# Fast feed-forward up-projection: one 512-column matmul for the high and low input halves in two products per tile, with the folding and reordering this needs

A Trainium2 kernel in raw Bass, reviewed for correctness before it was run.

## The reference

~~~python
import math
import jax, jax.numpy as jnp
from jax import lax
import numpy as np
D_MODEL = 1024
BATCH = 1
SEQ = 512
DEPTH = 2
CHUNK = 64
Q_BLOCK = 128
EPS = 1e-6
D_PLE = 256
D_FF = 2816
A_HEADS = 8
A_KV_HEADS = 2
A_HEAD_DIM = 64
A_WINDOW = 128
A_WINDOW_CHUNKS = A_WINDOW // CHUNK
S5_CH = 256
S5_GROUP = 16
S5_GROUPS = S5_CH // S5_GROUP
S5_STATE = 64
C_HEADS = 8
C_HEAD_DIM = 64
C_Q_RANK = 256
C_KV_RANK = 128
IDX_HEADS = 4
IDX_DIM = 64
TOPK_MAX = 256
D_HEADS = 4
D_HEAD_DIM = 64
EV_WIDTHS = (A_HEADS * A_HEAD_DIM, A_KV_HEADS * A_HEAD_DIM, A_KV_HEADS * A_HEAD_DIM, S5_CH)
EV_IN = A_HEADS * A_HEAD_DIM + 2 * A_KV_HEADS * A_HEAD_DIM + S5_CH
EV_OUT = A_HEADS * A_HEAD_DIM + S5_CH
OD_WIDTHS = (C_Q_RANK, C_KV_RANK, IDX_DIM, IDX_HEADS,
             2 * D_HEADS * D_HEAD_DIM, 2 * D_HEADS * D_HEAD_DIM, 2 * D_HEADS * D_HEAD_DIM)
OD_IN = C_Q_RANK + C_KV_RANK + IDX_DIM + IDX_HEADS + 6 * D_HEADS * D_HEAD_DIM
OD_OUT = C_HEADS * C_HEAD_DIM + 2 * D_HEADS * D_HEAD_DIM
kernel_name = 'hybrid_streaming_encoder'
def rms_norm(x, g):
    xf = x.astype(jnp.float32)
    y = xf * lax.rsqrt(jnp.mean(xf * xf, axis=-1, keepdims=True) + EPS)
    return (y * g.astype(jnp.float32)).astype(x.dtype)
def swiglu(h, w_gate, w_up, w_down):
    return (jax.nn.silu(h @ w_gate) * (h @ w_up)) @ w_down
def split_cols(z, widths):
    out, start = [], 0
    for w in widths:
        out.append(z[..., start:start + w])
        start += w
    return out
def to_blocks(a):
    b, t = a.shape[:2]
    return jnp.moveaxis(a.reshape(b, t // Q_BLOCK, Q_BLOCK, *a.shape[2:]), 1, 0)
def from_blocks(a):
    nb, b, qb = a.shape[:3]
    return jnp.moveaxis(a, 0, 1).reshape(b, nb * qb, *a.shape[3:])
def sliding_window_sink_attention(q, k, v, sinks):
    b, t = q.shape[:2]
    nc = t // CHUNK
    g = A_HEADS // A_KV_HEADS
    qc = q.reshape(b, nc, CHUNK, A_KV_HEADS, g, A_HEAD_DIM)
    kc = k.reshape(b, nc, CHUNK, A_KV_HEADS, A_HEAD_DIM)
    vc = v.reshape(b, nc, CHUNK, A_KV_HEADS, A_HEAD_DIM)
    def band(a):
        parts = [jnp.pad(a, ((0, 0), (j, 0), (0, 0), (0, 0), (0, 0)))[:, :nc]
                 for j in range(A_WINDOW_CHUNKS - 1, -1, -1)]
        return jnp.concatenate(parts, axis=2)
    kb, vb = band(kc), band(vc)
    s = jnp.einsum('bnqkgd,bnskd->bnkgqs', qc, kb).astype(jnp.float32) * (A_HEAD_DIM ** -0.5)
    src_chunk = (jnp.arange(nc)[:, None] - (A_WINDOW_CHUNKS - 1)
                 + jnp.arange(A_WINDOW_CHUNKS * CHUNK)[None, :] // CHUNK)
    valid = (src_chunk >= 0)[None, :, None, None, None, :]
    s = jnp.where(valid, s, -jnp.inf)
    sink = sinks.astype(jnp.float32).reshape(1, 1, A_KV_HEADS, g, 1, 1)
    m = jnp.maximum(jnp.max(s, axis=-1, keepdims=True), sink)
    e = jnp.exp(s - m)
    pr = e / (jnp.sum(e, axis=-1, keepdims=True) + jnp.exp(sink - m))
    o = jnp.einsum('bnkgqs,bnskd->bnqkgd', pr.astype(v.dtype), vb)
    return o.reshape(b, t, A_HEADS * A_HEAD_DIM)
def _complex_linear_combine(earlier, later):
    a1r, a1i, b1r, b1i = earlier
    a2r, a2i, b2r, b2i = later
    return (a1r * a2r - a1i * a2i, a1r * a2i + a1i * a2r,
            a2r * b1r - a2i * b1i + b2r, a2r * b1i + a2i * b1r + b2i)
def s5_mixer(u, lam_re, lam_im, log_dt, b_re, b_im, c_re, c_im, d_skip, w_glu):
    f32 = jnp.float32
    bsz, t = u.shape[:2]
    uf = u.astype(f32).reshape(bsz, t, S5_GROUPS, S5_GROUP)
    lr, li = lam_re.astype(f32), lam_im.astype(f32)
    dt = jnp.exp(log_dt.astype(f32))[:, None]
    mag = jnp.exp(lr * dt)
    ar, ai = mag * jnp.cos(li * dt), mag * jnp.sin(li * dt)
    den = lr * lr + li * li
    zr = ((ar - 1.0) * lr + ai * li) / den
    zi = (ai * lr - (ar - 1.0) * li) / den
    br, bi = b_re.astype(f32), b_im.astype(f32)
    bbr = zr[..., None] * br - zi[..., None] * bi
    bbi = zr[..., None] * bi + zi[..., None] * br
    xr = jnp.einsum('btgp,gnp->btgn', uf, bbr)
    xi = jnp.einsum('btgp,gnp->btgn', uf, bbi)
    shape = (1, t, S5_GROUPS, S5_STATE)
    elems = (jnp.broadcast_to(ar, shape), jnp.broadcast_to(ai, shape), xr, xi)
    _, _, sr, si = lax.associative_scan(_complex_linear_combine, elems, axis=1)
    y = (jnp.einsum('btgn,gpn->btgp', sr, c_re.astype(f32))
         - jnp.einsum('btgn,gpn->btgp', si, c_im.astype(f32))
         + d_skip.astype(f32) * uf)
    y = jax.nn.gelu(y.reshape(bsz, t, S5_CH))
    y = y * jax.nn.sigmoid(y @ w_glu.astype(f32))
    return y.astype(u.dtype)
def dsa_mixer(c_q, c_kv, k_idx, w_idx, q_norm, kv_norm, w_uq, w_uk, w_uv, w_qidx):
    f32 = jnp.float32
    b, t = c_q.shape[:2]
    topk = min(TOPK_MAX, t // 4)
    cq = rms_norm(c_q, q_norm)
    ckv = rms_norm(c_kv, kv_norm)
    q = (cq @ w_uq).reshape(b, t, C_HEADS, C_HEAD_DIM)
    q_lat = jnp.einsum('bthd,rhd->bthr', q, w_uk)
    q_idx = (cq @ w_qidx).reshape(b, t, IDX_HEADS, IDX_DIM)
    w_h = w_idx * (IDX_HEADS ** -0.5)
    key_pos = jnp.arange(t)
    def block(args):
        qi, ql, wh, blk = args
        pos = blk * Q_BLOCK + jnp.arange(Q_BLOCK)
        limit = (pos // CHUNK + 1) * CHUNK
        visible = key_pos[None, :] < limit[:, None]
        score = jnp.einsum('bqhd,bsd->bqhs', qi, k_idx).astype(f32) * (IDX_DIM ** -0.5)
        score = jnp.einsum('bqhs,bqh->bqs', jax.nn.relu(score), wh.astype(f32))
        score = jnp.where(visible[None], score, -jnp.inf)
        _, idx = lax.top_k(score, topk)
        sel_ok = idx < limit[None, :, None]
        c_sel = jax.vmap(lambda c, i: c[i])(ckv, idx)
        s = jnp.einsum('bqhr,bqkr->bqhk', ql, c_sel).astype(f32) * (C_HEAD_DIM ** -0.5)
        s = jnp.where(sel_ok[:, :, None, :], s, -jnp.inf)
        pr = jax.nn.softmax(s, axis=-1).astype(c_sel.dtype)
        ctx = jnp.einsum('bqhk,bqkr->bqhr', pr, c_sel)
        return jnp.einsum('bqhr,rhd->bqhd', ctx, w_uv)
    nb = t // Q_BLOCK
    out = lax.map(block, (to_blocks(q_idx), to_blocks(q_lat), to_blocks(w_h), jnp.arange(nb)))
    return from_blocks(out).reshape(b, t, C_HEADS * C_HEAD_DIM)
def diff_attention(q, k, v, lam_q1, lam_k1, lam_q2, lam_k2, head_norm, lam_init):
    f32 = jnp.float32
    b, t = q.shape[:2]
    lam = (jnp.exp(jnp.sum(lam_q1.astype(f32) * lam_k1.astype(f32)))
           - jnp.exp(jnp.sum(lam_q2.astype(f32) * lam_k2.astype(f32))) + lam_init)
    key_pos = jnp.arange(t)
    def block(args):
        qb, blk = args
        pos = blk * Q_BLOCK + jnp.arange(Q_BLOCK)
        visible = key_pos[None, :] < ((pos // CHUNK + 1) * CHUNK)[:, None]
        s = jnp.einsum('bqhjd,bshjd->bhjqs', qb, k).astype(f32) * (D_HEAD_DIM ** -0.5)
        a = jax.nn.softmax(jnp.where(visible, s, -jnp.inf), axis=-1)
        attn = a[:, :, 0] - lam * a[:, :, 1]
        return jnp.einsum('bhqs,bshe->bqhe', attn.astype(v.dtype), v)
    nb = t // Q_BLOCK
    o = from_blocks(lax.map(block, (to_blocks(q), jnp.arange(nb))))
    o = rms_norm(o, head_norm) * (1.0 - lam_init)
    return o.reshape(b, t, D_HEADS * 2 * D_HEAD_DIM)
def setup_inputs(seed: int = 0) -> dict:
    key = jax.random.key(seed)
    ks = iter(jax.random.split(key, 40))
    n_ev = (DEPTH + 1) // 2
    n_od = DEPTH // 2
    G, N, P = S5_GROUPS, S5_STATE, S5_GROUP
    def nrm(shape, scale):
        return jax.random.normal(next(ks), shape, jnp.float32) * scale
    def gain(shape):
        return 1.0 + nrm(shape, 0.02)
    x = nrm((BATCH, SEQ, D_MODEL), 1.0)
    p = nrm((DEPTH, BATCH, SEQ, D_PLE), 1.0)
    norms = gain((DEPTH, 4, D_MODEL))
    ffn_w_gate = nrm((DEPTH, 2, D_MODEL, D_FF), D_MODEL ** -0.5)
    ffn_w_up = nrm((DEPTH, 2, D_MODEL, D_FF), D_MODEL ** -0.5)
    ffn_w_down = nrm((DEPTH, 2, D_FF, D_MODEL), D_FF ** -0.5)
    ple_w_gate = nrm((DEPTH, D_MODEL, D_MODEL), D_MODEL ** -0.5)
    ple_w_proj = nrm((DEPTH, D_PLE, D_MODEL), D_PLE ** -0.5)
    ev_w_in = nrm((n_ev, D_MODEL, EV_IN), D_MODEL ** -0.5)
    ev_w_out = nrm((n_ev, EV_OUT, D_MODEL), EV_OUT ** -0.5)
    a_sinks = nrm((n_ev, A_HEADS), 0.5)
    s5_lam_re = -0.5 + nrm((n_ev, G, N), 0.01)
    s5_lam_im = (jnp.broadcast_to(math.pi * jnp.arange(N, dtype=jnp.float32), (n_ev, G, N))
                 + nrm((n_ev, G, N), 0.01))
    s5_log_dt = jax.random.uniform(next(ks), (n_ev, G), jnp.float32, math.log(1e-3), math.log(1e-1))
    s5_b_re = nrm((n_ev, G, N, P), P ** -0.5)
    s5_b_im = nrm((n_ev, G, N, P), P ** -0.5)
    s5_c_re = nrm((n_ev, G, P, N), (2 * N) ** -0.5)
    s5_c_im = nrm((n_ev, G, P, N), (2 * N) ** -0.5)
    s5_d = nrm((n_ev, G, P), 1.0)
    s5_w_glu = nrm((n_ev, S5_CH, S5_CH), S5_CH ** -0.5)
    od_w_in = nrm((n_od, D_MODEL, OD_IN), D_MODEL ** -0.5)
    od_w_out = nrm((n_od, OD_OUT, D_MODEL), OD_OUT ** -0.5)
    c_q_norm = gain((n_od, C_Q_RANK))
    c_kv_norm = gain((n_od, C_KV_RANK))
    c_w_uq = nrm((n_od, C_Q_RANK, C_HEADS * C_HEAD_DIM), C_Q_RANK ** -0.5)
    c_w_uk = nrm((n_od, C_KV_RANK, C_HEADS, C_HEAD_DIM), C_KV_RANK ** -0.5)
    c_w_uv = nrm((n_od, C_KV_RANK, C_HEADS, C_HEAD_DIM), C_KV_RANK ** -0.5)
    c_w_qidx = nrm((n_od, C_Q_RANK, IDX_HEADS * IDX_DIM), C_Q_RANK ** -0.5)
    d_lam_q1 = nrm((n_od, D_HEAD_DIM), 0.1)
    d_lam_k1 = nrm((n_od, D_HEAD_DIM), 0.1)
    d_lam_q2 = nrm((n_od, D_HEAD_DIM), 0.1)
    d_lam_k2 = nrm((n_od, D_HEAD_DIM), 0.1)
    d_head_norm = gain((n_od, 2 * D_HEAD_DIM))
    final_norm = gain((D_MODEL,))
    return {'x': x, 'p': p, 'norms': norms, 'ffn_w_gate': ffn_w_gate, 'ffn_w_up': ffn_w_up,
            'ffn_w_down': ffn_w_down, 'ple_w_gate': ple_w_gate, 'ple_w_proj': ple_w_proj,
            'ev_w_in': ev_w_in, 'ev_w_out': ev_w_out, 'a_sinks': a_sinks,
            's5_lam_re': s5_lam_re, 's5_lam_im': s5_lam_im, 's5_log_dt': s5_log_dt,
            's5_b_re': s5_b_re, 's5_b_im': s5_b_im, 's5_c_re': s5_c_re, 's5_c_im': s5_c_im,
            's5_d': s5_d, 's5_w_glu': s5_w_glu, 'od_w_in': od_w_in, 'od_w_out': od_w_out,
            'c_q_norm': c_q_norm, 'c_kv_norm': c_kv_norm, 'c_w_uq': c_w_uq, 'c_w_uk': c_w_uk,
            'c_w_uv': c_w_uv, 'c_w_qidx': c_w_qidx, 'd_lam_q1': d_lam_q1, 'd_lam_k1': d_lam_k1,
            'd_lam_q2': d_lam_q2, 'd_lam_k2': d_lam_k2, 'd_head_norm': d_head_norm,
            'final_norm': final_norm}
def reference(x, p, norms, ffn_w_gate, ffn_w_up, ffn_w_down, ple_w_gate, ple_w_proj,
              ev_w_in, ev_w_out, a_sinks, s5_lam_re, s5_lam_im, s5_log_dt, s5_b_re, s5_b_im,
              s5_c_re, s5_c_im, s5_d, s5_w_glu, od_w_in, od_w_out, c_q_norm, c_kv_norm,
              c_w_uq, c_w_uk, c_w_uv, c_w_qidx, d_lam_q1, d_lam_k1, d_lam_q2, d_lam_k2,
              d_head_norm, final_norm):
    b, t, _ = x.shape
    h = x
    for i in range(DEPTH):
        j = i // 2
        h = h + 0.5 * swiglu(rms_norm(h, norms[i, 0]), ffn_w_gate[i, 0], ffn_w_up[i, 0], ffn_w_down[i, 0])
        hn = rms_norm(h, norms[i, 1])
        if i % 2 == 0:
            zq, zk, zv, zu = split_cols(hn @ ev_w_in[j], EV_WIDTHS)
            o_a = sliding_window_sink_attention(
                zq.reshape(b, t, A_HEADS, A_HEAD_DIM),
                zk.reshape(b, t, A_KV_HEADS, A_HEAD_DIM),
                zv.reshape(b, t, A_KV_HEADS, A_HEAD_DIM), a_sinks[j])
            o_b = s5_mixer(zu, s5_lam_re[j], s5_lam_im[j], s5_log_dt[j], s5_b_re[j], s5_b_im[j],
                           s5_c_re[j], s5_c_im[j], s5_d[j], s5_w_glu[j])
            mix = jnp.concatenate([o_a, o_b], axis=-1) @ ev_w_out[j]
        else:
            cq, ckv, kidx, widx, dq, dk, dv = split_cols(hn @ od_w_in[j], OD_WIDTHS)
            o_c = dsa_mixer(cq, ckv, kidx, widx, c_q_norm[j], c_kv_norm[j], c_w_uq[j],
                            c_w_uk[j], c_w_uv[j], c_w_qidx[j])
            lam_init = 0.8 - 0.6 * math.exp(-0.3 * i)
            o_d = diff_attention(
                dq.reshape(b, t, D_HEADS, 2, D_HEAD_DIM),
                dk.reshape(b, t, D_HEADS, 2, D_HEAD_DIM),
                dv.reshape(b, t, D_HEADS, 2 * D_HEAD_DIM),
                d_lam_q1[j], d_lam_k1[j], d_lam_q2[j], d_lam_k2[j], d_head_norm[j], lam_init)
            mix = jnp.concatenate([o_c, o_d], axis=-1) @ od_w_out[j]
        h = h + mix
        h = h + 0.5 * swiglu(rms_norm(h, norms[i, 2]), ffn_w_gate[i, 1], ffn_w_up[i, 1], ffn_w_down[i, 1])
        gate = jax.nn.sigmoid(rms_norm(h, norms[i, 3]) @ ple_w_gate[i])
        h = h + gate * (p[i] @ ple_w_proj[i])
    return rms_norm(h, final_norm)
_drawn_inputs = setup_inputs
def setup_inputs(seed=0):
    import zlib
    import numpy as np
    out = dict(_drawn_inputs(seed))
    spreads = {}
    factors = {'a_sinks': 8.0,
     's5_lam_re': 8.0,
     's5_lam_im': 2.698,
     's5_log_dt': 2.872,
     's5_b_re': 3.719,
     's5_b_im': 3.673,
     's5_c_re': 3.687,
     's5_c_im': 3.732,
     'c_q_norm': 7.604,
     'c_kv_norm': 8.0,
     'd_lam_q1': 5.243,
     'd_lam_q2': 8.0,
     'd_head_norm': 8.0,
     'final_norm': 2.837}
    for name, (base, spread) in spreads.items():
        noise = np.random.default_rng([zlib.crc32(name.encode()), seed]).standard_normal(out[name].shape)
        drawn = base * np.exp(spread * noise) if base else spread * noise
        out[name] = __import__('jax').numpy.asarray(drawn.astype(out[name].dtype))
    for name, factor in factors.items():
        out[name] = (out[name] * factor).astype(out[name].dtype)
    return out
~~~

## The kernel before

This version passed the check below.

Parts that the change does not touch are left out, as marked.

~~~python
from contextlib import ExitStack
import math
import concourse.bass as bass
from concourse import mybir
F32 = mybir.dt.float32
F32R = mybir.dt.float32r
I32 = mybir.dt.int32
ACT = mybir.ActivationFunctionType
ALU = mybir.AluOpType
AX_X = mybir.AxisListType.X
MULT, ADD, SUB = ALU.mult, ALU.add, ALU.subtract
P = 128
D = 1024
T = 512
FF = 2816
KD = D // P
NF = FF // P
BLOCKS = 8
SLOTS = 4
AHEAD = 2
EPS = 1e-6
GROUP = 4
QB = 128
NQ = T // QB
CH = 64
HD = 64
SCALE = HD ** -0.5
HEADS = 8
MASKED = -1e30
LOWEST = -3e38
KEEP = 128
PLE_K = 2
LAM_INIT = 0.8 - 0.6 * math.exp(-0.3)
NORMS = 9
# ... lines 35 to 39 left out
FFN_UP, FFN_DOWN = 2 * NF, NF
PLAINS = (6, 6, 6, 6)
PLAIN_BANKS = ((0, 1), (2, 3), (5, 6), (0, 1), (2, 3), (0, 1))
SQUARED = (2, 6)
FAST_BEFORE = tuple(sum(NF - p for p in PLAINS[:f]) for f in range(4))
HALF = T // 2
KH = KD // 2
EV_IN, EV_OUT, OD_IN, OD_OUT = 8, 6, 16, 8
PLE_ORDER = ("P0", "G0", "G1", "G2", "G3", "G4", "P1", "G5", "G6", "G7")
LENGTHS = (FFN_UP + FFN_DOWN, EV_IN, EV_OUT, FFN_UP + FFN_DOWN, len(PLE_ORDER),
           FFN_UP + FFN_DOWN, OD_IN, OD_OUT, FFN_UP + FFN_DOWN, len(PLE_ORDER))
STARTS = tuple(sum(LENGTHS[:i]) for i in range(len(LENGTHS) + 1))
CHUNKS = STARTS[-1]
TWO_PI = (6.28125, 0.0019340515, 1.2556659e-06)
LN2 = (0.693359375, -2.12194440e-04)
ROUND = 1.5 * 2.0 ** 23
IDX = 4
CHOOSING = tuple(m for m in range(NQ) if (m + 1) * QB > KEEP)
ROUNDS = KEEP // 8
OD_IN_ORDER = (0, 1, 2, 3) + tuple(4 * kind + i for i in range(4) for kind in (1, 2, 3))
OD_OUT_ORDER = ((0, 2), (0, 3), (1, 2), (1, 3), (0, 0), (0, 1), (1, 0), (1, 1))
D_UNITS = 4 * NQ
UNITS = D_UNITS + NQ * HEADS // 2
GROUPS = UNITS + 3
Z_GROUPS = 12
C_PREP = tuple([(kind, i) for i in range(4) for kind in ("q", "k")] + [("v", i) for i in range(4)])
C_PREP_AT = {12: (0, 1), 13: (2, 3), 14: (4, 5), 15: (6, 7), 16: (8,), 18: (9,), 20: (10,), 22: (11,)}
D_TURNS = {24: (0, 1), 26: (2, 3)}
C_HIGH = {23: 0, 27: 1, 31: 2}
D_TILES = {29: 0, 30: 1, 31: 2, 32: 3, 33: 4}
LAST_TILES = (5, 6, 7)
SELECTS = {4: 1, 6: 1, 7: 5, 8: 5, 9: 4, 10: 4, 11: 4, 12: 3, 13: 4, 14: 1}
GROUP_SELECTS = {12: 2, 13: 2, 14: 2, 15: 2, 16: 2, 17: 2, 18: 1, 19: 1, 20: 1, 21: 1, 22: 1, 23: 1, 24: 1,
                 25: 1, 26: 1, 27: 1}
STEPS = ROUNDS + 2
DVE_AHEAD = 6
# ... lines 76 to 85 left out
def keys_of(u):
    kind, a, b = unit_of(u)
    return ((b if kind == "d" else a) + 1) * QB
def chunk_at(place):
    if STARTS[6] <= place < STARTS[7]:
        return STARTS[6] + OD_IN_ORDER[place - STARTS[6]]
    if STARTS[7] <= place < STARTS[8]:
        group, m = OD_OUT_ORDER[place - STARTS[7]]
        return STARTS[7] + group * (OD_OUT // 2) + m
    return place
def encoder(nc, A, out):
    with ExitStack() as ctx:
        def sb(name, shape, dt=F32):
            where = nc.sbuf_base
            return ctx.enter_context(nc.sbuf_tensor(name, shape, dt)), where
        def sem(name):
            return ctx.enter_context(nc.semaphore(name))
        h, _ = sb("h", [P, KD, T])
        x_hi, at_x = sb("x_hi", [P, KD, T], F32R)
        x_lo, at_x_lo = sb("x_lo", [P, KD, T], F32R)
        act_hi, at_hi = sb("act_hi", [P, NF * T], F32R)
        act_lo, at_lo = sb("act_lo", [P, NF * T], F32R)
        raw, _ = sb("raw", [P, SLOTS, BLOCKS, P])
        w_hi, _ = sb("w_hi", [P, SLOTS, BLOCKS, P], F32R)
        w_lo, _ = sb("w_lo", [P, SLOTS, BLOCKS, P], F32R)
        t1, at_t1 = sb("t1", [P, 2, T])
        t2, at_t2 = sb("t2", [P, 2, T])
        square, at_square = sb("square", [P, 2, T])
        std, at_std = sb("std", [P, T])
        sumsq, at_sumsq = sb("sumsq", [P, T])
        rstd, _ = sb("rstd", [P, T])
        ident, _ = sb("ident", [P, P])
        ones, _ = sb("ones", [P, P])
        minus, _ = sb("minus", [P, 1])
        gains, _ = sb("gains", [P, NORMS, KD])
        eps, _ = sb("eps", [P, 1])
        s5_par, _ = sb("s5_par", [P, 3, S5_J])
        sc, _ = sb("sc", [P, 40, S5_J])
# ... lines 124 to 225 left out
        ps = ctx.enter_context(nc.psum_tensor("ps", [P, 8, T], F32))
        scratch_u = nc.dram_tensor("scratch_u", [S5_G * S5_P, S5_L, S5_C], F32).ap()
        scratch_y = nc.dram_tensor("scratch_y", [S5_G * S5_P, S5_L, S5_C], F32).ap()
# ... lines 229 to 244 left out
        rstd_ready = sem("rstd_ready")
        tile_done = sem("tile_done")
        z_ready = sem("z_ready")
        p_loaded = sem("p_loaded")
        p_hi_ready = sem("p_hi_ready")
        p_ready = sem("p_ready")
        ple_scaled = sem("ple_scaled")
        ple_gate = sem("ple_gate")
        ple_term = sem("ple_term")
        x_free = sem("x_free")
        stored = sem("stored")
        out_ready = sem("out_ready")
        end = {n: sem(f"end_{n}") for n in ("square", "sums", "std", "rstd", "diag", "spread",
                                            "copied", "gained", "out")}
        ffn_sems = {n: sem(f"ffn_{n}") for n in (
            "gate_scaled", "silu_done", "up_scaled", "prod_done", "act_hi_ready", "act_ready")}
        fast = {n: sem(f"fast_{n}") for n in (
            "x_gained", "x_normed", "x_sums", "x_hi", "x_ready", "w_sums", "t_hi",
            "t_ready", "product", "copied")}
        tab = sem("tab")
        tab_act = sem("tab_act")
        tab_pe = sem("tab_pe")
        tab_taps = sem("tab_taps")
        tab_zero = sem("tab_zero")
        tab_c = sem("tab_c")
        tab_moved = sem("tab_moved")
        tab_in = sem("tab_in")
        glu_loaded = sem("glu_loaded")
        pads_ready = sem("pads_ready")
        u_moved = sem("u_moved")
        u_sorted = sem("u_sorted")
        y_moved = sem("y_moved")
        s5 = {n: sem(f"s5_{n}") for n in ("x_done", "step", "state_ready", "y_done", "y_copied",
                                          "skip_done", "gelu_done", "glu_done", "gate_ready",
                                          "prod_done", "hi_ready", "lo_ready")}
        ev = {n: sem(f"ev_{n}") for n in ("v_turned", "v_ready", "scores", "max", "bias", "exp",
                                          "sink_exp", "recip", "normed", "turned",
# ... lines 282 to 294 left out
        def split_hi(act, first, j, i=0):
# ... lines 296 to 299 left out
            if not isinstance(i, int) or first + 4 * i + j >= SLOTS:
                act.wait_ge(chunk_used, i * 4 + (first + j - SLOTS + 1))
            act.activation(w_hi[:, slot], raw[:, slot], ACT.Copy).then_inc(hi_ready, 1)
        def split_lo(dve, first, j, i=0):
            if isinstance(i, int) and first + 4 * i + j >= CHUNKS:
# ... lines 305 to 307 left out
            dve.tensor_tensor(w_lo[:, slot], raw[:, slot], w_hi[:, slot].bitcast(F32), SUB)\
               .then_inc(split_ready, 1)
        def counted(each, f, i, b, n):
            return i * (2 * each) + (each * (b - PLAINS[f] + FAST_BEFORE[f]) + n)
        def halves_of(first, b):
# ... lines 313 to 315 left out
            return {"own": slice(turn, turn + 2), "B11": turn, "B21": turn + 1,
                    "T13": slice((turn + 2), (turn + 4)), "T1": turn + 2, "T3": turn + 3,
                    "T24": slice(t2, t4 + 1, t4 - t2), "T2": t2, "T4": t4,
                    "B22": (turn + 7) % (2 * SLOTS)}
        def banks_of(b):
            return ((5, 6, 7), (0, 1, 2))[b % 2]
        def quarter(a, o):
            rows = slice(0, KH) if o == 4 else slice(KH, KD)
            return a[:, rows, slice(HALF, T) if o == 6 else slice(0, HALF)]
# ... lines 325 to 328 left out
        AFTER = 8
        POOL_OUT = 2
# ... lines 331 to 352 left out
        def ffn_up_dve(dve, f, n, first):
# ... lines 354 to 356 left out
            def gate(t):
                dve.wait_ge(chunk_used, first + 2 * t + 1)
                dve.tensor_tensor(t1[:, t % 2], ps[:, PLAIN_BANKS[t][0]], rstd[:], MULT)\
                   .then_inc(s["gate_scaled"], 1)
            def up(t):
                dve.wait_ge(chunk_used, first + 2 * t + 2)
                dve.tensor_tensor(t2[:, t % 2], ps[:, PLAIN_BANKS[t][1]], rstd[:], MULT)\
                   .then_inc(s["up_scaled"], 1)
            def plain_product(t):
                dve.wait_ge(s["up_scaled"], t + 1 + NF * f)
                dve.wait_ge(s["silu_done"], t + 1 + NF * f)
                dve.tensor_tensor(act_f[:, t * T:(t + 1) * T], t2[:, t % 2], t1[:, t % 2], MULT)\
                   .then_inc(s["prod_done"], 1)
            def normalised(pair):
                rows = slice(2 * pair, 2 * pair + 2)
                dve.wait_ge(fast["x_gained"], KD * f + 2 * pair + 2)
                dve.tensor_tensor(xn[:, rows], xn[:, rows],
                                  rstd[:].unsqueeze(1).to_broadcast([P, 2, T]), MULT)\
                   .then_inc(fast["x_normed"], 1)
            def weight_sums(i, b):
# ... lines 377 to 380 left out
                dve.tensor_tensor(w_sum[:, 0:2], own[:, 0:4:3],
                                  own[:, 2].unsqueeze(1).to_broadcast([P, 2, T]), ADD)\
                   .then_inc(fast["w_sums"], 1)
                dve.wait_ge(fast["w_sums"], counted(3, f, i, b, 1))
                dve.tensor_tensor(w_sum[:, 2], w_sum[:, 0], own[:, 3], ADD)\
                   .then_inc(fast["w_sums"], 1)
                dve.wait_ge(fast["w_sums"], counted(3, f, i, b, 2))
                dve.tensor_tensor(w_sum[:, 3], w_sum[:, 2], own[:, 1], ADD)\
                   .then_inc(fast["w_sums"], 1)
            def sums_lo(i, b, which):
                at = halves_of(first, b)[("T24", "T13")[which]]
                src = w_sum[:, 2:4] if which == 0 else w_sum[:, 0:2]
                turned = isinstance(i, int) and 2 * i + b < plain + 2
                dve.wait_ge(fast["t_hi"], counted(2, f, i, b, 2 - which if turned else 1 + which))
                dve.tensor_tensor(wf_lo[:, at], src, wf_hi[:, at].bitcast(F32), SUB)\
                   .then_inc(fast["t_ready"], 1)
            def own_lo(i, b, which):
                slot = slot_of(first, 2 * b)
                at = halves_of(first, b)[("own", "B22")[which]]
                src = raw_half[:, 2 * slot:2 * slot + 2] if which == 0 else raw_half[:, 2 * slot + 3]
                dve.wait_ge(hi_ready, i * 4 + (first + 2 * b + which + 1))
                dve.tensor_tensor(wf_lo[:, at], src, wf_hi[:, at].bitcast(F32), SUB)\
                   .then_inc(split_ready, 1)
            def gate_left(i, b):
                dve.wait_ge(fast["product"], counted(5, f, i, b, 4))
                dve.wait_ge(fast["copied"], counted(4, f, i, b, 1))
                dve.tensor_tensor(t1[:, b % 2, 0:HALF], ps[:, banks_of(b)[1], 0:HALF],
                                  part_sum[:, 0, HALF:], ADD).then_inc(s["gate_scaled"], 1)
            def up_right(i, b):
                dve.wait_ge(fast["copied"], counted(4, f, i, b, 4))
                dve.tensor_tensor(t2[:, b % 2, HALF:], part_sum[:, 3, HALF:], part_sum[:, 1, HALF:],
                                  ADD)
            def up_left(i, b):
                dve.wait_ge(chunk_used, i * 4 + (first + 2 * b + 1))
                dve.tensor_tensor(t2[:, b % 2, 0:HALF], ps[:, banks_of(b)[2], 0:HALF],
                                  part_sum[:, 2, HALF:], ADD).then_inc(s["up_scaled"], 1)
            def product(i, b):
                dve.wait_ge(s["up_scaled"], i * 2 + (b + 1) + NF * f)
                dve.wait_ge(s["silu_done"], i * 2 + (b + 1) + NF * f)
                dve.scalar_tensor_tensor(out=act_f[:, bass.ds((i * 2 + b) * T, T)],
                                         in0=t2[:, b % 2], scalar=-1.0, in1=t1[:, b % 2],
                                         op0=MULT, op1=MULT).then_inc(s["prod_done"], 1)
            def residual_sums():
                done = 4 * f
                right, left = slice(HALF, T), slice(0, HALF)
                upper, lower = slice(0, KH), slice(KH, KD)
# ... lines 427 to 429 left out
                dve.tensor_tensor(x_sum[:, 2], xn[:, upper, left], xn[:, upper, right], SUB)\
                   .then_inc(fast["x_sums"], 1)
                dve.wait_ge(fast["x_sums"], done + 1)
                dve.scalar_tensor_tensor(out=x_sum[:, 1], in0=x_sum[:, 0], scalar=-1.0,
                                         in1=xn[:, upper, left], op0=MULT, op1=SUB)\
                   .then_inc(fast["x_sums"], 1)
                dve.wait_ge(fast["x_sums"], done + 3)
                dve.scalar_tensor_tensor(out=x_sum[:, 3], in0=x_sum[:, 1], scalar=-1.0,
                                         in1=xn[:, lower, left], op0=MULT, op1=SUB)\
                   .then_inc(fast["x_sums"], 1)
            def residual_lo(o):
                dve.wait_ge(fast["x_hi"], 7 * f + o + 1)
                if o < 4:
                    dst, src, hi = xs_lo[:, o], x_sum[:, o], xs_hi[:, o]
                elif o == 4:
                    dst, src, hi = corner_lo[:], quarter(xn, o), corner_hi[:]
                else:
                    dst, src, hi = (quarter(a, o) for a in (x_lo, xn, x_hi))
                dve.tensor_tensor(dst, src, hi.bitcast(F32), SUB).then_inc(fast["x_ready"], 1)
            def opening_tile():
                weight_sums(pair, 1)
                gate_left(pair, 0)
                own_lo(pair, 1, 0)
                sums_lo(pair, 1, 1)
                up_right(pair, 0)
                sums_lo(pair, 1, 0)
                own_lo(pair, 1, 1)
                up_left(pair, 0)
                product(pair, 0)
            def fast_tile(i, b):
                weight_sums(i, b + 1)
                sums_lo(i, b + 1, 0)
                gate_left(i, b)
                own_lo(i, b + 1, 0)
                up_right(i, b)
                sums_lo(i, b + 1, 1)
                own_lo(i, b + 1, 1)
                up_left(i, b)
                product(i, b)
            def last_tile(i, b):
                act_low(dve, f, 0)
                act_low(dve, f, 1)
                gate_left(i, b)
                split_lo(dve, first, FFN_UP)
                up_right(i, b)
                split_lo(dve, first, FFN_UP + 1)
                up_left(i, b)
                product(i, b)
            def passage_of_six():
                split_lo(dve, first, 2)
                split_lo(dve, first, 3)
                if n != 4:
                    split_lo(dve, first, 4)
                if n == 0:
                    split_lo(dve, first, 5)
                reciprocal_root(dve, n)
                gate(0)
                up(0)
                normalised(0)
                normalised(1)
                if n == 4:
                    split_lo(dve, first, 4)
                if n:
                    split_lo(dve, first, 5)
                plain_product(0)
                normalised(2)
# ... lines 496 to 578 left out
        def down_dve(dve, n, first, steps, q, scale, after=None, early={}, beside=(), split=0, f=None):
            def update(k):
# ... lines 581 to 583 left out
                else:
                    dve.wait_ge(chunk_used, first + steps * (group + 1))
                dve.scalar_tensor_tensor(out=h[:, k], in0=ps[:, (4, 0)[group] + d], scalar=scale,
                                         in1=h[:, k], op0=MULT, op1=ADD).then_inc(h_ready, 1)
# ... lines 588 to 611 left out
        def embedding_lo(dve, layer):
            dve.wait_ge(p_hi_ready, layer + 1)
            dve.tensor_tensor(p_lo[:], p_raw[:], p_hi[:].bitcast(F32), SUB).then_inc(p_ready, 1)
        def ple_dve(dve, layer, n, first, last=False):
            def finish_halves(k):
                for half in range(2):
                    cols = slice(half * T // 2, (half + 1) * T // 2)
                    dve.wait_ge(ple_gate, KD * layer + k + 1 + half)
                    dve.tensor_tensor(t2[:, k % 2, cols], ps[:, 4 + k % GROUP, cols],
                                      t1[:, k % 2, cols], MULT).then_inc(ple_term, 1)
                    dve.wait_ge(ple_term, KD * layer + k + 1 + half)
                    dve.tensor_tensor(h[:, k, cols], h[:, k, cols], t2[:, k % 2, cols], ADD)\
# ... lines 624 to 630 left out
            for j, what in enumerate(PLE_ORDER):
                if what != "G1":
                    split_lo(dve, first, AHEAD + j)
                if what[0] == "G":
# ... lines 635 to 638 left out
                    if k == KD - 1 and n + 1 < NORMS - 1:
                        for tile in range(KD - 2):
                            gained_lo(dve, n + 1, tile)
                    dve.wait_ge(chunk_used, first + j + 1)
                    if k >= GROUP:
                        dve.wait_ge(chunk_used, first + PLE_ORDER.index("P1") + 1)
                    if last and k == KD - 1:
                        for half in range(2):
                            cols = slice(half * T // 2, (half + 1) * T // 2)
                            dve.tensor_tensor(t1[:, k % 2, cols], ps[:, k % GROUP, cols],
                                              rstd[:, cols], MULT).then_inc(ple_scaled, 1)
                        finish_halves(k)
                        continue
# ... lines 652 to 656 left out
            if n + 1 < NORMS - 1:
                gained_lo(dve, n + 1, KD - 1)
        def scale_tile(dve, n, first, j, bank, dsts):
            dve.wait_ge(chunk_used, first + j + 1)
            for dst, rows in dsts:
                last = dve.tensor_tensor(dst, ps[rows, bank], rstd[rows], MULT)
# ... lines 663 to 754 left out
        AR, AI, UR, UI, DEN, ZR, ZI, TA, TB = range(20, 29)
        SINKS = 36
        LAM = 30
        TAB = {}
        def row(r, n=1):
            return sc[:, r:r + n]
        FULL = [P, S5_J, S5_P]
# ... lines 762 to 1277 left out
        def sum_squares(pool, n, between=None):
            done = sums_before(n)
            for k in range(KD - 1 if n == NORMS - 1 else KD):
# ... lines 1281 to 1290 left out
                else:
                    pool.tensor_tensor(square[:, k % 2], h[:, k], h[:, k], MULT)\
                        .then_inc(sum_step, 1)
                    done += 1
                    pool.wait_ge(sum_step, done)
                pool.tensor_tensor(sumsq[:], sumsq[:], square[:, k % 2], ADD).then_inc(sum_step, 1)
                done += 1
                pool.wait_ge(sum_step, done)
        def s5_loads(pool):
            pool.wait_ge(chunk_used, STARTS[0] + FFN_UP)
            for dst, name in ((b_re, "s5_b_re"), (b_im, "s5_b_im"), (c0_re, "s5_c_re"),
                              (c0_im, "s5_c_im")):
                pool.dma_start(dst[:], A[name]).then_inc(tab_in, 16)
        def placed_zero(pool):
            pool.wait_ge(chunk_used, STARTS[0] + FFN_UP + NF // 2 + 6)
            pool.memset(placed[:], 0.0).then_inc(tab_zero, 1)
        def ev_pool(pool):
# ... lines 1308 to 1311 left out
            for m in range(NQ):
                if m == 2:
                    pool.wait_ge(chunk_used, STARTS[2])
                    pool.dma_start(w_glu[:], A["w_glu"]).then_inc(glu_loaded, 16)
                pool.wait_ge(ev["recip"], m + 1)
# ... lines 1317 to 1319 left out
        def load_embedding(pool, layer, segment):
            pool.wait_ge(chunk_used, STARTS[segment + 1] - NF // 2 + 3)
            pool.dma_start(p_raw[:], A["pT"][layer].rearrange("(k p) t -> p k t", p=P))\
                .then_inc(p_loaded, 16)
        def od_pool(pool):
            pool.wait_ge(chunk_used, STARTS[6])
            for dst, name in ((w_qidx, "w_qidx"), (w_uq, "w_uq"), (w_uk, "w_uk"), (w_uv, "w_uv"),
                              (lam_vec, "lam_vec")):
# ... lines 1328 to 1361 left out
        def _(pool):
# ... lines 1363 to 1371 left out
            sum_squares(pool, 1, placed_zero)
            pool.wait_ge(chunk_used, STARTS[1])
            ev_pool(pool)
            sum_squares(pool, 2)
# ... lines 1376 to 1384 left out
            for k in range(POOL_OUT):
                pool.tensor_scalar(result[:, k], h[:, k], gains[:, 8, k:k + 1], None, MULT)\
                    .then_inc(end["gained"], 1)
            pool.wait_ge(end["copied"], 1)
            pool.wait_ge(end["gained"], POOL_OUT)
            for k in range(POOL_OUT):
# ... lines 1391 to 1403 left out
        def act_high(act, f, t, first=None):
            span = slice(t * T, (t + 1) * T)
            act.wait_ge(ffn_sems["prod_done"], t + 1 + NF * f)
            if t >= 2:
                act.wait_ge(chunk_used, first - 1)
            act.activation(act_hi[:, span], act_f[:, span], ACT.Copy)\
               .then_inc(ffn_sems["act_hi_ready"], 1)
# ... lines 1411 to 1413 left out
        def ffn_up_act(act, f, n, first, split=True):
# ... lines 1415 to 1417 left out
            def silu(tile):
                act.wait_ge(s["gate_scaled"], tile + 1 + NF * f)
                act.activation(t1[:, tile % 2], t1[:, tile % 2], ACT.Silu).then_inc(s["silu_done"], 1)
            def gained(ks):
                if n == 0:
# ... lines 1423 to 1426 left out
            def own_hi(i, b, which):
# ... lines 1428 to 1431 left out
                if isinstance(i, int) and 2 * i + b == plain:
                    act.wait_ge(chunk_used, first + 2 * plain - (3, 0)[which])
                elif which == 0:
                    act.wait_ge(fast["product"], counted(5, f, i, b - 1, 4))
                else:
                    act.wait_ge(chunk_used, i * 4 + (first + 2 * b - 1))
                act.activation(wf_hi[:, at], src, ACT.Copy).then_inc(hi_ready, 1)
            def sums_hi(i, b, which):
                at = halves_of(first, b)[("T24", "T13")[which]]
                src = w_sum[:, 2:4] if which == 0 else w_sum[:, 0:2]
                if isinstance(i, int) and 2 * i + b == plain:
                    act.wait_ge(chunk_used, first + 2 * plain - (1, 2)[which])
                else:
                    act.wait_ge(fast["product"], counted(5, f, i, b - 1, (3, 5)[which]))
                act.wait_ge(fast["w_sums"], counted(3, f, i, b, (3, 1)[which]))
                act.activation(wf_hi[:, at], src, ACT.Copy).then_inc(fast["t_hi"], 1)
            def copy_part(i, b, which):
                bank = banks_of(b)[(0, 2, 0, 0)[which]]
                act.wait_ge(fast["product"], counted(5, f, i, b, (1, 2, 3, 5)[which]))
                act.wait_ge(s["up_scaled" if which else "gate_scaled"], i * 2 + b + NF * f)
                act.activation(part_sum[:, which, HALF:], ps[:, bank, 0:HALF],
                               ACT.Copy).then_inc(fast["copied"], 1)
            def silu_left(i, b):
                act.wait_ge(s["gate_scaled"], i * 2 + (b + 1) + NF * f)
                act.activation(t1[:, b % 2, 0:HALF], t1[:, b % 2, 0:HALF], ACT.Silu)
            def silu_right(i, b):
                act.wait_ge(chunk_used, i * 4 + (first + 2 * b + 2))
                act.wait_ge(s["prod_done"], i * 2 + (b - 1) + NF * f)
                act.activation(t1[:, b % 2, HALF:], ps[:, banks_of(b)[0], 0:HALF], ACT.Silu)\
                   .then_inc(s["silu_done"], 1)
            def residual_hi(o):
                if o < 4:
                    act.wait_ge(fast["x_sums"], 4 * f + (1, 3, 3, 4)[o])
                    dst, src = xs_hi[:, o], x_sum[:, o]
                else:
                    if o == 4:
                        act.wait_ge(fast["x_normed"], 4 * f + 4)
                        dst = corner_hi[:]
                    else:
                        act.wait_ge(chunk_used, first + 2 * plain)
                        dst = quarter(x_hi, o)
                    src = quarter(xn, o)
                act.activation(dst, src, ACT.Copy).then_inc(fast["x_hi"], 1)
            def opening_tile():
                copy_part(pair, 0, 0)
                copy_part(pair, 0, 1)
                copy_part(pair, 0, 2)
# ... lines 1479 to 1496 left out
            def last_tile(i, b):
# ... lines 1498 to 1501 left out
                copy_part(i, b, 2)
                act.wait_ge(fast["product"], counted(5, f, i, b, 4))
                split_hi(act, first, FFN_UP)
                copy_part(i, b, 3)
# ... lines 1506 to 1606 left out
        def embedding_hi(act, layer):
            act.wait_ge(p_loaded, 16 * (layer + 1))
            act.activation(p_hi[:], p_raw[:], ACT.Copy).then_inc(p_hi_ready, 1)
        def ple_act(act, layer, n, first, last=False):
            for j, what in enumerate(PLE_ORDER):
                if what != "G1":
                    split_hi(act, first, AHEAD + j)
                if what[0] == "G":
# ... lines 1615 to 1629 left out
                    act.wait_ge(ple_scaled, KD * layer + k + 1)
                    act.activation(t1[:, k % 2], t1[:, k % 2], ACT.Sigmoid).then_inc(ple_gate, 1)
            if n + 1 < NORMS - 1:
                act.wait_ge(chunk_used, first + len(PLE_ORDER))
                gained_hi(act, n + 1, KD - 1)
        def s5_turned_act(act):
# ... lines 1636 to 1641 left out
        def s5_taps_act(act):
            act.wait_ge(tab_pe, 5)
            act.activation(taps[:], ps[0:S5_P, 4:8].rearrange("p b (g x) -> p (b g) x", g=4),
                           ACT.Copy).then_inc(tab_taps, 1)
        def ev_in_act(act, n, first):
            split_hi(act, first, AHEAD)
            split_hi(act, first, AHEAD + 1)
            root(act, n)
            for j in range(EV_IN - 1):
                split_hi(act, first, AHEAD + 2 + j)
                if j == 1:
                    for t in range(S5_T):
                        act.wait_ge(z_ready, t + 1)
                        act.activation(u_sc[:, t], u_ch[:, t].rearrange("p (c s) -> p s c", s=S5_L),
                                       ACT.Copy).then_inc(u_sorted, 1)
                if j == 4:
                    act.wait_ge(ev["v_turned"], 1)
                    act.activation(v_band[:], ps[:, 6:8].rearrange("p b (n x) -> p (b n) x", n=4),
                                   ACT.Copy).then_inc(ev["v_ready"], 1)
                    exps(act, 0)
                if j == 5:
# ... lines 1663 to 1676 left out
        def turned(act, i):
            if i == 0:
                act.wait_ge(tab_moved, 16 * S5_L)
            for kv in range(2):
                act.wait_ge(ev["turned"], 2 * i + kv + 1)
                act.activation(prob_t[:, i % 2, 4 * kv:4 * kv + 4],
                               ps[:, ev_turn_bank(i) + kv].rearrange("p (m q) -> p m q", m=NQ),
                               ACT.Copy).then_inc(ev["turned_copied"], 1)
        def out_hi(act, i):
            act.wait_ge(ev["pv"], i + 1)
# ... lines 1687 to 1713 left out
        def od_act(act):
# ... lines 1715 to 1753 left out
            def d_out(u, squared):
# ... lines 1755 to 1757 left out
                if not squared:
                    act.wait_ge(od_s["pv"], u + 1)
                    act.activation(o_d[:, hh], ps[:, 7], ACT.Copy).then_inc(od_s["d_raw"], 1)
                    return
                act.wait_ge(od_s["d_raw"], 5 * hh + 1)
# ... lines 1763 to 1845 left out
        def _(act):
# ... lines 1847 to 1889 left out
            act.wait_ge(end["spread"], 2)
            act.activation(rstd[:], ps[:, 2], ACT.Copy).then_inc(end["copied"], 1)
        def in_chunk(pe, first, j, bank, i=0, n=None, rhs=(x_hi, x_lo), between=None, freed=None,
                     rows=range(KD)):
            slot = slot_of(first, j)
# ... lines 1895 to 1912 left out
            if rows[-1] == KD - 1:
                last.then_inc(chunk_used, 1)
        def down_chunk(pe, first, j, group, start, stop_, rhs_hi, rhs_lo, i=0, whole=True,
                       inside={}):
            slot = slot_of(first, j)
            pe.wait_ge(split_ready, i * 4 + (first + j + 1))
            for d in range(GROUP):
# ... lines 1920 to 1927 left out
                if stop_ and d < GROUP - 1 and whole:
                    last.then_inc(tile_done, 1)
            last.then_inc(chunk_used, 1)
        def squares(pe, n):
            if n == 0:
# ... lines 1933 to 1936 left out
        def ffn_up_pe(pe, f, n, first):
# ... lines 1938 to 1944 left out
            plain = PLAINS[f]
            for j in range(2 if n == 4 else 0, 2 * plain):
                t, half = divmod(j, 2)
                before = [e for e in range(t) if PLAIN_BANKS[e] == PLAIN_BANKS[t]]
                if before:
                    pe.wait_ge(s[("gate_scaled", "up_scaled")[half]], before[-1] + 1 + NF * f)
                in_chunk(pe, first, j, PLAIN_BANKS[t][half], n=n if j == 0 else None)
                if j == (0 if n in SQUARED else 1):
                    squares(pe, n)
            def product(bank, at, hi, lo, start, stop, done):
                for k in range(KH):
                    cols = slice(k * P, (k + 1) * P)
                    for part, (w, x) in enumerate(((wf_hi, hi), (wf_hi, lo), (wf_lo, hi))):
                        last = pe.matmul(ps[:, bank, 0:HALF], w[:, at, cols], x[:, k],
                                         start=(start and k == 0 and part == 0),
                                         stop=(stop and k == KH - 1 and part == 2),
                                         skip_group_check=True)
                last.then_inc(done, 1)
            def fast_tile(i, b):
                first_bank, left_bank, right_bank = banks_of(b)
                at = halves_of(first, b)
                def mixed(o):
                    return xs_hi[:, o], xs_lo[:, o]
                def unmixed(o):
                    if o == 4:
                        return corner_hi, corner_lo
                    return quarter(x_hi, o), quarter(x_lo, o)
                pe.wait_ge(split_ready, i * 4 + (first + 2 * b + 1))
                pe.wait_ge(fast["x_ready"], 7 * f + 5)
                pe.wait_ge(s["silu_done"], i * 2 + (b - 1) + NF * f)
                product(first_bank, at["B11"], *unmixed(4), True, False, fast["product"])
                turned = isinstance(i, int) and 2 * i + b < plain + 2
                pe.wait_ge(fast["t_ready"], counted(2, f, i, b, 1 if turned else 2))
                pe.wait_ge(s["up_scaled"], i * 2 + (b - 1) + NF * f)
                product(right_bank, at["T1"], *mixed(0), True, False, fast["product"])
                if turned:
                    pe.wait_ge(fast["t_ready"], counted(2, f, i, b, 2))
                pe.wait_ge(fast["copied"], counted(4, f, i, b, 1))
                product(first_bank, at["T2"], *mixed(1), False, False, fast["product"])
                pe.wait_ge(fast["x_ready"], 7 * f + 6)
                pe.wait_ge(s["gate_scaled"], i * 2 + (b - 1) + NF * f)
                product(left_bank, at["B21"], *unmixed(5), True, True, fast["product"])
                pe.wait_ge(fast["copied"], counted(4, f, i, b, 3))
                product(first_bank, at["T3"], *mixed(2), False, False, fast["product"])
                pe.wait_ge(split_ready, i * 4 + (first + 2 * b + 2))
                product(right_bank, at["B22"], *mixed(3), False, True, chunk_used)
                pe.wait_ge(fast["x_ready"], 7 * f + 7)
                pe.wait_ge(fast["copied"], counted(4, f, i, b, 4))
                product(first_bank, at["T4"], *unmixed(6), False, True, chunk_used)
            fast_tile(plain // 2, 0)
            fast_tile(plain // 2, 1)
            with pe.Fori(plain // 2 + 1, NF // 2, 1) as i:
                fast_tile(i, 0)
                fast_tile(i, 1)
        def down_pe(pe, first, steps, ready, between={}, tiles=None, inside={}):
            for group in range(2):
                begin = first + steps * group
                def rhs(a, m):
                    return lambda row: a[:, bass.ds((m * 2 + row) * T, T)]
                def static(a, m):
                    return lambda row: a[:, (m * 2 + row) * T:(m * 2 + row + 1) * T]
                def chunk(m):
                    if group == 0:
                        ready(pe, m)
                    rhs_hi, rhs_lo = static(act_hi, m), static(act_lo, m)
                    if tiles and m < 2:
                        rhs_hi, rhs_lo = ((lambda row, part=part: part[2 * m + row][:])
# ... lines 2012 to 2036 left out
        def ple_pe(pe, layer, n, first):
            for j, what in enumerate(PLE_ORDER):
                k = int(what[1])
                if what[0] == "P":
# ... lines 2041 to 2047 left out
                    for d in range(GROUP):
                        for row in range(2):
                            b = row * GROUP + d
                            for part, (w, x) in enumerate(((w_hi, p_hi), (w_hi, p_lo), (w_lo, p_hi))):
                                last = pe.matmul(ps[:, 4 + d], w[:, slot, b], x[:, row],
                                                 start=(row == 0 and part == 0),
                                                 stop=(row == 1 and part == 2))
                    last.then_inc(chunk_used, 1)
                    continue
                if k == 3:
# ... lines 2058 to 2164 left out
        def y_part(pe, c, state, last):
# ... lines 2166 to 2172 left out
            if last:
                done.then_inc(s5["y_done"], 1)
        EV_INSIDE = {4: {4: v_turn_pe},
                     5: {1: lambda pe: scores(pe, 0), 3: s5_x_pe},
# ... lines 2177 to 2516 left out
def kernel(**inputs):
# ... lines 2518 to 2522 left out
    A = {k: nc.dram_tensor("in_" + k, v.shape, mybir.dt.from_np(v.dtype), kind="ExternalInput").ap()
         for k, v in arrays.items()}
    out = nc.dram_tensor("out", (D, T), F32, kind="ExternalOutput").ap()
# ... lines 2526 to 2529 left out
~~~

## The change

In each fast tile, two of the three products that read unmixed quarters of the input (B21 and T4) stop issuing separate matmuls for weight-high by input-high and weight-high by input-low. The two input parts now sit in one tensor, `x_parts`, so a single 512-column matmul streams both: the high result lands in the left half of the bank and the low result in the right half. The Vector and Scalar engines then add the two halves, under three new semaphores. The elementwise product of a tile moves into the start of the next tile, so the Vector engine does not idle while the last Silu runs.

~~~diff
--- before.py
+++ after.py
@@ -100,10 +100,11 @@
             return ctx.enter_context(nc.sbuf_tensor(name, shape, dt)), where
         def sem(name):
             return ctx.enter_context(nc.semaphore(name))
         h, _ = sb("h", [P, KD, T])
-        x_hi, at_x = sb("x_hi", [P, KD, T], F32R)
-        x_lo, at_x_lo = sb("x_lo", [P, KD, T], F32R)
+        x_parts, at_x = sb("x_parts", [P, 2, KD, T], F32R)
+        x_hi, x_lo = x_parts[:, 0], x_parts[:, 1]
+        at_x_lo = at_x + 4 * KD * T
         act_hi, at_hi = sb("act_hi", [P, NF * T], F32R)
         act_lo, at_lo = sb("act_lo", [P, NF * T], F32R)
         raw, _ = sb("raw", [P, SLOTS, BLOCKS, P])
         w_hi, _ = sb("w_hi", [P, SLOTS, BLOCKS, P], F32R)
@@ -259,9 +260,9 @@
         ffn_sems = {n: sem(f"ffn_{n}") for n in (
             "gate_scaled", "silu_done", "up_scaled", "prod_done", "act_hi_ready", "act_ready")}
         fast = {n: sem(f"fast_{n}") for n in (
             "x_gained", "x_normed", "x_sums", "x_hi", "x_ready", "w_sums", "t_hi",
-            "t_ready", "product", "copied")}
+            "t_ready", "product", "copied", "folded", "half_copied", "right_scaled")}
         tab = sem("tab")
         tab_act = sem("tab_act")
         tab_pe = sem("tab_pe")
         tab_taps = sem("tab_taps")
@@ -403,10 +404,18 @@
                    .then_inc(split_ready, 1)
             def gate_left(i, b):
                 dve.wait_ge(fast["product"], counted(5, f, i, b, 4))
                 dve.wait_ge(fast["copied"], counted(4, f, i, b, 1))
-                dve.tensor_tensor(t1[:, b % 2, 0:HALF], ps[:, banks_of(b)[1], 0:HALF],
-                                  part_sum[:, 0, HALF:], ADD).then_inc(s["gate_scaled"], 1)
+                left = ps[:, banks_of(b)[1]]
+                dve.tensor_tensor(t1[:, b % 2, 0:HALF], left[:, 0:HALF],
+                                  part_sum[:, 0, HALF:], ADD).then_inc(fast["folded"], 1)
+                dve.wait_ge(fast["folded"], counted(1, f, i, b, 1))
+                dve.tensor_tensor(t1[:, b % 2, 0:HALF], left[:, HALF:], t1[:, b % 2, 0:HALF],
+                                  ADD).then_inc(s["gate_scaled"], 1)
+            def gate_right(i, b):
+                dve.wait_ge(fast["half_copied"], counted(1, f, i, b, 1))
+                dve.tensor_tensor(t1[:, b % 2, HALF:], ps[:, banks_of(b)[0], 0:HALF],
+                                  t1[:, b % 2, HALF:], ADD).then_inc(fast["right_scaled"], 1)
             def up_right(i, b):
                 dve.wait_ge(fast["copied"], counted(4, f, i, b, 4))
                 dve.tensor_tensor(t2[:, b % 2, HALF:], part_sum[:, 3, HALF:], part_sum[:, 1, HALF:],
                                   ADD)
@@ -454,27 +463,31 @@
                 up_right(pair, 0)
                 sums_lo(pair, 1, 0)
                 own_lo(pair, 1, 1)
                 up_left(pair, 0)
-                product(pair, 0)
+                gate_right(pair, 0)
             def fast_tile(i, b):
+                dve.wait_ge(fast["t_ready"], counted(2, f, i, b, 2))
                 weight_sums(i, b + 1)
+                product(i, b - 1)
                 sums_lo(i, b + 1, 0)
                 gate_left(i, b)
                 own_lo(i, b + 1, 0)
                 up_right(i, b)
                 sums_lo(i, b + 1, 1)
                 own_lo(i, b + 1, 1)
                 up_left(i, b)
-                product(i, b)
+                gate_right(i, b)
             def last_tile(i, b):
+                product(i, b - 1)
                 act_low(dve, f, 0)
                 act_low(dve, f, 1)
                 gate_left(i, b)
                 split_lo(dve, first, FFN_UP)
                 up_right(i, b)
                 split_lo(dve, first, FFN_UP + 1)
                 up_left(i, b)
+                gate_right(i, b)
                 product(i, b)
             def passage_of_six():
                 split_lo(dve, first, 2)
                 split_lo(dve, first, 3)
@@ -1456,9 +1469,12 @@
                 act.activation(t1[:, b % 2, 0:HALF], t1[:, b % 2, 0:HALF], ACT.Silu)
             def silu_right(i, b):
                 act.wait_ge(chunk_used, i * 4 + (first + 2 * b + 2))
                 act.wait_ge(s["prod_done"], i * 2 + (b - 1) + NF * f)
-                act.activation(t1[:, b % 2, HALF:], ps[:, banks_of(b)[0], 0:HALF], ACT.Silu)\
+                act.activation(t1[:, b % 2, HALF:], ps[:, banks_of(b)[0], HALF:], ACT.Copy)\
+                   .then_inc(fast["half_copied"], 1)
+                act.wait_ge(fast["right_scaled"], counted(1, f, i, b, 1))
+                act.activation(t1[:, b % 2, HALF:], t1[:, b % 2, HALF:], ACT.Silu)\
                    .then_inc(s["silu_done"], 1)
             def residual_hi(o):
                 if o < 4:
                     act.wait_ge(fast["x_sums"], 4 * f + (1, 3, 3, 4)[o])
@@ -1959,21 +1975,30 @@
                                          start=(start and k == 0 and part == 0),
                                          stop=(stop and k == KH - 1 and part == 2),
                                          skip_group_check=True)
                 last.then_inc(done, 1)
+            def paired(bank, at, both, start, stop, done):
+                for k in range(KH):
+                    cols = slice(k * P, (k + 1) * P)
+                    pe.matmul(ps[:, bank], wf_hi[:, at, cols], both[:, :, k],
+                              start=(start and k == 0), stop=False, skip_group_check=True)
+                    last = pe.matmul(ps[:, bank, 0:HALF], wf_lo[:, at, cols], both[:, 0, k],
+                                     start=False, stop=(stop and k == KH - 1),
+                                     skip_group_check=True)
+                last.then_inc(done, 1)
             def fast_tile(i, b):
                 first_bank, left_bank, right_bank = banks_of(b)
                 at = halves_of(first, b)
                 def mixed(o):
                     return xs_hi[:, o], xs_lo[:, o]
-                def unmixed(o):
-                    if o == 4:
-                        return corner_hi, corner_lo
-                    return quarter(x_hi, o), quarter(x_lo, o)
+                def corner():
+                    return corner_hi, corner_lo
+                def both(o):
+                    return x_parts[:, :, KH:KD, slice(HALF, T) if o == 6 else slice(0, HALF)]
                 pe.wait_ge(split_ready, i * 4 + (first + 2 * b + 1))
                 pe.wait_ge(fast["x_ready"], 7 * f + 5)
                 pe.wait_ge(s["silu_done"], i * 2 + (b - 1) + NF * f)
-                product(first_bank, at["B11"], *unmixed(4), True, False, fast["product"])
+                product(first_bank, at["B11"], *corner(), True, False, fast["product"])
                 turned = isinstance(i, int) and 2 * i + b < plain + 2
                 pe.wait_ge(fast["t_ready"], counted(2, f, i, b, 1 if turned else 2))
                 pe.wait_ge(s["up_scaled"], i * 2 + (b - 1) + NF * f)
                 product(right_bank, at["T1"], *mixed(0), True, False, fast["product"])
@@ -1982,16 +2007,16 @@
                 pe.wait_ge(fast["copied"], counted(4, f, i, b, 1))
                 product(first_bank, at["T2"], *mixed(1), False, False, fast["product"])
                 pe.wait_ge(fast["x_ready"], 7 * f + 6)
                 pe.wait_ge(s["gate_scaled"], i * 2 + (b - 1) + NF * f)
-                product(left_bank, at["B21"], *unmixed(5), True, True, fast["product"])
+                paired(left_bank, at["B21"], both(5), True, True, fast["product"])
                 pe.wait_ge(fast["copied"], counted(4, f, i, b, 3))
                 product(first_bank, at["T3"], *mixed(2), False, False, fast["product"])
                 pe.wait_ge(split_ready, i * 4 + (first + 2 * b + 2))
                 product(right_bank, at["B22"], *mixed(3), False, True, chunk_used)
                 pe.wait_ge(fast["x_ready"], 7 * f + 7)
                 pe.wait_ge(fast["copied"], counted(4, f, i, b, 4))
-                product(first_bank, at["T4"], *unmixed(6), False, True, chunk_used)
+                paired(first_bank, at["T4"], both(6), False, True, chunk_used)
             fast_tile(plain // 2, 0)
             fast_tile(plain // 2, 1)
             with pe.Fori(plain // 2 + 1, NF // 2, 1) as i:
                 fast_tile(i, 0)
~~~

## The check

The check is the build for the chip, then a run in the instruction-level simulator with its race detector on. The run must end, and the outputs must be finite and agree with the reference within bounds. The ways it can end:

A. it passes
B. a data race: two accesses to the same memory (SBUF, PSUM or DRAM) that nothing orders, a PSUM bank conflict among them
C. a semaphore race: a wait that different increments can meet, or an increment or clear that is not ordered with a wait and can change what the wait sees
D. deadlock or hang: instructions wait on each other for ever, whether the build finds the cycle, the simulator stops, or the run times out
E. NaN or inf turns up in an output or on the way
F. wrong values: finite, but they differ from the reference by more than the check allows
G. a read of memory that was never written or still holds another tile's data, or an access out of bounds
H. the build refuses the kernel: no space, an operand or instruction that the hardware rules do not allow, or a check of the builder such as low-precision accumulation
I. the chip stops the program with an error

## The review, before the run

**PSUM contents.** For `left_bank`, `paired` opens with `start` on the whole bank. Four full-width matmuls accumulate, and the four `wf_lo` ones touch only `0:HALF`.

For `first_bank`, T4 runs with start False, so columns `HALF:` depend on their written bits. B11 opened the bank with start True on `0:HALF`. The Trainium skill's PSUM page says such a start clears the bits of the whole 2 KiB bank on the quadrants written. T2 and T3 write only `0:HALF`. T4 therefore overwrites `HALF:` at k=0 and accumulates for k=1..3, so stale plain-tile data does not leak in.

The three terms hi·hi, hi·lo and lo·hi are all still present. The right halves are read only by `gate_left` and `silu_right`. The up outputs use earlier partial sums and `right_bank`, which are unchanged.

**Operands.** `both(o)` covers rows KH:KD and the same columns as `quarter` for o=5 and o=6. `both[:, :, k]` is [P, 2, 256], or 512 columns, against `ps[:, bank]`. Each Vector add has one PSUM input. `at_x_lo = at_x + 4 * KD * T` is 16384 bytes on, where the old tensor began. An unusual shape check on a 3-D moving operand is a small risk. So is group tracking, since the matmul with `stop` writes only `0:HALF`; `skip_group_check=True` should cover it.

**Bank reuse.** PE returns to a bank two tiles later.
- `first_bank` waits for `silu_done` of tile b-2. That now follows `half_copied` and `right_scaled`, so both readers are finished.
- `left_bank` waits for `gate_scaled`, which is now incremented by the second fold.
- ACT and DVE read `first_bank` one after the other through `half_copied`.
- The down pass on banks 5 to 7 starts behind `act_low`, which follows `product(i, b - 1)` and its `silu_done` wait.

**Counts.** `counted(1, f, i, b, 1)` is the number of fast tiles so far plus one. `folded`, `half_copied` and `right_scaled` each rise once per tile, 16 per FFN. `product` still rises five times per tile. The new wait on `t_ready` asks for 2·idx+2. At fast tile 1 that is 4: two from tile 0 and two from `opening_tile`.

**Moved product.** `opening_tile` leaves tile 0 to `fast_tile(pair, 1)`. Each later tile does its predecessor's, and `last_tile` does two. With b=0, `product(i, -1)` uses buffer 1, offset (2i-1)·T, and waits for 2i completed tiles, all of which is correct. In the loop i is at least 4, so the offset is positive.

**Write-after-read.**
- `w_sum`: the moved product no longer stands before `weight_sums`, and the added `t_ready` wait replaces it.
- `t1`, `t2` against `product(b-2)`: before `gate_left(b)`, `product(b-1)` waits for `up_scaled` of b-1. `up_left` raises it after `product(b-2)` in DVE order.
- `t1` right half: ACT waits for `prod_done` of b-2 before its copy. DVE and ACT then alternate through `half_copied` and `right_scaled`.
- `part_sum[:, 0]`: the next copy waits for `gate_scaled`.

**Deadlock.** This place deserves the least trust. ACT now stops inside `silu_right(b)` until DVE reaches `gate_right(b)`. DVE gets there only after `own_lo(b+1, 1)`, which needs ACT's `own_hi(b+1, 1)`. If ACT issued that after `silu_right(b)`, the cycle would close.

Those ACT lines are not shown. However, `own_hi(b+1, 1)` waits for the B22 increment and `silu_right(b)` for the later T4 one, so the natural order is the safe one. The omitted line count fits ten calls per tile, with `silu_right` inside its own tile. The same question holds for `split_hi(FFN_UP + 1)` in `last_tile`. DVE already waited for `silu_done` at the position where `gate_right` now stands.

**Numerics.** Only the order of fp32 additions changes.

A 82, B 4, C 1, D 5, E 1, F 3, G 1, H 3, I 0.
Forecast: A.

## The result

The version passed the check. It also gave the right result on a Trainium2 chip.

## An earlier try

An earlier version of this change failed with a data race:

~~~text
RaceCondition: Single-core race (core 0)
WRITE(w_sum_141) without proper synchronization with prior op READ(w_sum_141) which is DVE instruction #75, but this WRITE is only synchronized with DVE instructions through #73.
Prior Instruction I-331 : DVE TensorTensor wait:S[fast_t_hi]>=3 out=[dt.float32r@w_lo_set+1024:[[4096, 128], [1, 1024]]] in=[dt.float32@w_sum_141_set:[[2048, 128], [1, 1024]], dt.float32@w_hi_set+1024:[[4096, 128], [1, 1024]]] op=AluOpType.subtract  update:S[fast_t_ready]++1
Current Instruction I-344 : DVE TensorTensor wait:S[raw_loaded1]>=80 out=[dt.float32@w_sum_141_set:[[2048, 128], [1, 1024]]] in=[dt.float32@raw_set:[[4096, 128], [1536, 2], [1, 512]], dt.float32@raw_set+1024:[[4096, 128], [0, 2], [1, 512]]] op=AluOpType.add  update:S[fast_w_sums]++1
~~~

From that version to this one:

~~~diff
--- before.py
+++ after.py
@@ -460,18 +460,19 @@
                 gate_left(pair, 0)
                 own_lo(pair, 1, 0)
                 sums_lo(pair, 1, 1)
                 up_right(pair, 0)
                 sums_lo(pair, 1, 0)
                 own_lo(pair, 1, 1)
                 up_left(pair, 0)
                 gate_right(pair, 0)
             def fast_tile(i, b):
+                dve.wait_ge(fast["t_ready"], counted(2, f, i, b, 2))
                 weight_sums(i, b + 1)
                 product(i, b - 1)
                 sums_lo(i, b + 1, 0)
                 gate_left(i, b)
                 own_lo(i, b + 1, 0)
                 up_right(i, b)
                 sums_lo(i, b + 1, 1)
                 own_lo(i, b + 1, 1)
                 up_left(i, b)
~~~

## Why

**`w_sum` reuse, where the earlier try failed.** The printed diff between the failed try and this version has a single line:

`dve.wait_ge(fast["t_ready"], counted(2, f, i, b, 2))`

The race message names a read with `wait:S[fast_t_hi]>=3` over the first 1024 elements of `w_sum`. With f=0, pair=3, b=1, `counted(2, f, i, b, 1)` is 12 − 10 + 1 = 3. The read is therefore `sums_lo(pair, 1, 1)` in `opening_tile`, which reads `w_sum[:, 0:2]`. The conflicting write covers the same elements and increments `fast_w_sums`, so it is the first add of `weight_sums(pair, 2)` in `fast_tile(pair, 1)`.

Before the change, `product` ended each tile. Its `up_scaled` wait is met by `up_left`, which stands after both `sums_lo` calls in the Vector queue. That wait incidentally ordered the next `weight_sums`. Moving `product` below `weight_sums` removed the order.

`gate_right` did not replace it. Its `half_copied` wait goes back through the Scalar engine. The reported "only synchronized with DVE instructions through #73" fits the second fold in `gate_left`, which is two Vector data instructions before `sums_lo(pair, 1, 1)`, given as #75.

The added wait asks for 12 − 10 + 2 = 4 at that tile: two increments for fast tile 0 and two from `opening_tile`. Both `sums_lo(b)` calls stand one tile earlier in the same queue, so the wait adds no circular dependency.

**The moved product.** `fast_tile(pair, 1)` performs tile 0's product, each later tile performs its predecessor's, and `last_tile` performs the last two. At b=0, `product(i, -1)` selects buffer 1 and offset (2i−1)·T and waits for 2i + NF·f. Reuse of `t1` and `t2` is covered: `product(b-1)` waits for `up_left(b-1)`, which follows `product(b-2)` in the queue, before `gate_left(b)` writes.

**The two folds.** The second add reads what the first wrote to `t1`, and `dve.wait_ge(fast["folded"], counted(1, f, i, b, 1))` orders them. Of the two, only the second raises `gate_scaled`. Had it stayed on the first, `silu_left` could have started on a half-formed sum (not run).

**The right half of `first_bank`.** T4 begins with start False on all 512 columns. It is right because B11 opened the bank with start True: the Trainium skill's PSUM page says this clears the written bits of the whole bank on the written quadrants. T2 and T3 stay within `0:HALF`, so T4's first write to the right half overwrites and the next three accumulate.

The bank's return waits on `silu_done`, now raised after `half_copied` and `right_scaled`. An increment left on the Copy could have let `product` read the right half of `t1` before its Silu (not run).

**Scalar and Vector alternation.** Inside `silu_right`, the Scalar engine waits for `right_scaled`. The holder, `gate_right(b)`, stands after `own_lo(b+1, 1)`, which needs the Scalar engine's `own_hi`. The run ended, so that order works, although the lines that place those calls are left out.

**Not settled.** The failed try isolates only the `w_sum` order. The other waits were not removed one by one, and whether placing `product` above `weight_sums` would also serve was not run.

## On a chip

Little is left open, since the version also gave the right result on a Trainium2 chip, whose written-bits rule for T4 is the one on the PSUM skill page. A right result in a chip run does not itself prove every ordering: the VectorE skill page says a same-engine read after a write can be stale without a wait, so the `folded` wait has a reason on the chip.

## The review in hindsight

The forecast was right, and the step that decides it is the line on `w_sum`: "the moved product no longer stands before `weight_sums`, and the added `t_ready` wait replaces it." That is exactly the difference between the failed try and this version. The review also worked out the count, 4 at fast tile 1, and where its increments come from.

The weighting was less sharp. The review put the least trust in the Scalar and Vector alternation, which turned out sound, and gave `w_sum` one line without naming the read and write that meet: `sums_lo(b, 1)` and the first add of `weight_sums(b + 1)`. That pair, both on `w_sum[:, 0:2]`, was the place with no other cover. The alternation rested on lines left out, and the review said so.

## What to carry to other kernels

When an instruction moves later in an engine's queue, list every access that its waits ordered for the instructions that used to follow it, including buffers it does not touch. Here moving `product` dropped the order on `w_sum`, and one wait on a completion count already being raised restored it. A Vector instruction that overwrites what an earlier Vector instruction reads needs a completion that covers that read; queue position alone did not satisfy the race detector. When a matmul with start False first reaches new columns of a bank, find the start that cleared their bits.
